# A change to a kernel

A Trainium2 kernel in raw Bass. Each change is traced through the code before it is run; then its result is given, and at the end why.

## The inputs

From the reference program:

~~~python
D_MODEL = 1024
BATCH = 1
SEQ = 256
DEPTH = 2
CHUNK = 64
Q_BLOCK = 128
HEAD_DIM = 64
A_HEADS = 8
A_KV_HEADS = 2
A_WINDOW = 128
A_WINDOW_CHUNKS = A_WINDOW // CHUNK
B_HEADS = 8
FORGET_BIAS_INIT = 2.0
C_HEADS = D_MODEL // (2 * HEAD_DIM)
A_Q = A_HEADS * HEAD_DIM
A_KV = A_KV_HEADS * HEAD_DIM
B_W = B_HEADS * HEAD_DIM
EVEN_IN = A_Q + 2 * A_KV + 3 * B_W + B_HEADS
EVEN_MIX = A_Q + B_W
C_QK = 2 * C_HEADS * HEAD_DIM
C_V = C_HEADS * 2 * HEAD_DIM
ODD_IN = 2 * C_QK + C_V
D_FF = 2816
N_EXPERTS = 8
TOP_K = 2
D_FF_EXPERT = 3584
MOE_BLOCK = 256
N_EVEN = (DEPTH + 1) // 2
N_ODD = DEPTH // 2
ALPHA = (2.0 * DEPTH) ** 0.25
BETA = (8.0 * DEPTH) ** -0.25
LN_EPS = 1e-5
RMS_EPS = 1e-5
NEG_INF = -1e30
kernel_name = "hybrid_swa_fox_diffattn_moe_deepnorm"
_drawn_inputs = setup_inputs
def setup_inputs(seed: int = 0) -> dict:
    key = jax.random.key(seed)
    ks = iter(jax.random.split(key, 32))
    def nrm(shape, scale):
        return scale * jax.random.normal(next(ks), shape, jnp.float32)
    D = D_MODEL
    return {
        "x": nrm((BATCH, SEQ, D), 1.0),
        "e_w_in": nrm((N_EVEN, D, EVEN_IN), D ** -0.5),
        "e_b_forget": FORGET_BIAS_INIT + nrm((N_EVEN, B_HEADS), 0.1),
        "e_sinks": nrm((N_EVEN, A_HEADS), 0.5),
        "e_w_out": nrm((N_EVEN, EVEN_MIX, D), BETA * EVEN_MIX ** -0.5),
        "e_ln1_g": 1.0 + nrm((N_EVEN, D), 0.02),
        "e_ln1_b": nrm((N_EVEN, D), 0.02),
        "e_w_gate": nrm((N_EVEN, D, D_FF), D ** -0.5),
        "e_w_up": nrm((N_EVEN, D, D_FF), D ** -0.5),
        "e_w_down": nrm((N_EVEN, D_FF, D), BETA * D_FF ** -0.5),
        "e_ln2_g": 1.0 + nrm((N_EVEN, D), 0.02),
        "e_ln2_b": nrm((N_EVEN, D), 0.02),
        "o_w_in": nrm((N_ODD, D, ODD_IN), D ** -0.5),
        "o_lambda_q1": nrm((N_ODD, HEAD_DIM), 0.1),
        "o_lambda_k1": nrm((N_ODD, HEAD_DIM), 0.1),
        "o_lambda_q2": nrm((N_ODD, HEAD_DIM), 0.1),
        "o_lambda_k2": nrm((N_ODD, HEAD_DIM), 0.1),
        "o_subln_g": 1.0 + nrm((N_ODD, 2 * HEAD_DIM), 0.02),
        "o_w_out": nrm((N_ODD, C_V, D), BETA * C_V ** -0.5),
        "o_ln1_g": 1.0 + nrm((N_ODD, D), 0.02),
        "o_ln1_b": nrm((N_ODD, D), 0.02),
        "o_w_router": nrm((N_ODD, D, N_EXPERTS), D ** -0.5),
        "o_w_gate": nrm((N_ODD, N_EXPERTS, D, D_FF_EXPERT), D ** -0.5),
        "o_w_up": nrm((N_ODD, N_EXPERTS, D, D_FF_EXPERT), D ** -0.5),
        "o_w_down": nrm((N_ODD, N_EXPERTS, D_FF_EXPERT, D), BETA * D_FF_EXPERT ** -0.5),
        "o_ln2_g": 1.0 + nrm((N_ODD, D), 0.02),
        "o_ln2_b": nrm((N_ODD, D), 0.02),
    }
def setup_inputs(seed=0):
    import zlib
    import numpy as np
    out = dict(_drawn_inputs(seed))
    spreads = {}
    factors = {'e_b_forget': 64.0,
     'e_sinks': 8.0,
     'o_lambda_q1': 3.264,
     'o_lambda_k1': 5.007,
     'o_lambda_q2': 3.233,
     'o_lambda_k2': 4.407,
     'o_subln_g': 7.521,
     'o_ln2_g': 7.793,
     'o_ln2_b': 7.844}
    for name, (base, spread) in spreads.items():
        noise = np.random.default_rng([zlib.crc32(name.encode()), seed]).standard_normal(out[name].shape)
        drawn = base * np.exp(spread * noise) if base else spread * noise
        out[name] = __import__('jax').numpy.asarray(drawn.astype(out[name].dtype))
    for name, factor in factors.items():
        out[name] = (out[name] * factor).astype(out[name].dtype)
    return out
~~~

## The kernel

This version passes the check below. Parts that the changes do not touch are left out, as marked.

~~~python
from contextlib import ExitStack
import numpy as np
import concourse.bass as bass
from concourse import mybir
ALU = mybir.AluOpType
ACT = mybir.ActivationFunctionType
AX_X = mybir.AxisListType.X
F32 = mybir.dt.float32
F32R = mybir.dt.float32r
I32 = mybir.dt.int32
P = 128
D = 1024
TOK = 256
TB = TOK // P
KT = D // P
# ... lines 16 to 20 left out
N_EXP = 8
# ... lines 22 to 26 left out
UNIT = 2048
FC = D_FF // 256
EC = D_FFE // 512
U_IN_E, U_OUT, U_FFN, U_IN_O = 10, 4, 3 * FC, 12
# ... lines 31 to 33 left out
K_OUT_O = K_IN_O + U_IN_O
N_DENSE = K_OUT_O + U_OUT
PER_EXP = 6 * EC
SPLIT_AHEAD = 3
N_MOE = N_EXP * PER_EXP
N_PASS1 = N_MOE + SPLIT_AHEAD
DENSE_SLOTS = 7
SLOTS = 14
assert N_DENSE % DENSE_SLOTS == 0 and PER_EXP % SLOTS == 0
assert N_DENSE % SPLIT_AHEAD == 0 and PER_EXP % SPLIT_AHEAD == 0
# ... lines 44 to 47 left out
EXP_ORDER = []
for _c in range(EC):
    EXP_ORDER += [("gate", _c, 0), ("gate", _c, 1), ("up", _c, 0), ("up", _c, 1)]
    if _c:
        EXP_ORDER += [("down", _c - 1, 0), ("down", _c - 1, 1)]
EXP_ORDER += [("down", EC - 1, 0), ("down", EC - 1, 1)]
C_ID, C_TRI, C_QS, C_IOTA, C_REV, C_TOK, C_ROW, C_END = 0, 128, 384, 388, 516, 524, 526, 534
BIAS_W = 384
B_A, B_B, B_C, B_END = 0, 384, 768, 1152
GROUPS = [("A", 0, 0), ("A", 1, 0), ("B", 0, 0), ("B", 1, 0),
          ("C", 0, 0), ("C", 1, 0), ("C", 0, 1), ("C", 1, 1)]
TR_BEFORE = [0]
# ... lines 60 to 66 stand in the diff
    if what == "down" and c + 1 < FC - 1:
        return c + 1
    return None
def slope(h):
    return 2.0 ** (-(h + 1))
def dense_slot(k):
    if k < N_DENSE:
        return k % DENSE_SLOTS, k // DENSE_SLOTS + 1
    return moe_slot(k - N_DENSE)
def moe_slot(m):
    s = (m + DENSE_SLOTS) % SLOTS
    return s, (N_DENSE // DENSE_SLOTS if s < DENSE_SLOTS else 0) + m // SLOTS + 1
# ... lines 79 to 82 left out
def trunk(nc, x_in, w_dense, w_moe, cst, bias_cst, vec_rows, sinks, b_forget, lam_rows, subln, w_router, out):
    with ExitStack() as ctx:
        def sb(name, shape, dt=F32):
            return ctx.enter_context(nc.sbuf_tensor(name, shape, dt))
        def sem(name):
            return ctx.enter_context(nc.semaphore(name))
        raw = sb("raw", [P, SLOTS * UNIT])
        whi = sb("whi", [P, SPLIT_AHEAD, UNIT], F32R)
        wlo = sb("wlo", [P, SPLIT_AHEAD, UNIT], F32R)
# ... lines 92 to 100 left out
        wr = sb("wr", [P, KT, N_EXP])
# ... lines 102 to 127 left out
        extra = raw[:, DENSE_SLOTS * UNIT:]
# ... lines 129 to 137 left out
        S = [extra[:, 6144 + 2048 * i:8192 + 2048 * i].rearrange("p (h n) -> p h n", h=8) for i in range(2)]
# ... lines 139 to 150 left out
        gb_last = raw[:, LAST_SLOT * UNIT:(LAST_SLOT + 1) * UNIT].rearrange("p (i n) -> p i n", i=2)
# ... lines 152 to 155 left out
        xo = raw[:, (LAST_SLOT + 1) * UNIT:(LAST_SLOT + 2) * UNIT].rearrange("p (t n) -> p t n", t=TB)
        bias = work[:, 0:B_END]
        xt_plain = [spare[:, 2048 - D * tb:3072 - D * tb].rearrange("p (k n) -> p k n", k=KT) for tb in range(TB)]
        sub_g = work[:, B_END:B_END + 128]
        lam_in = extra[:, 5520:5712].rearrange("p (i n) -> p i n", n=DH)
        lam_in2 = biasb[:, 0, 0:DH]
        ohot = work[:, 1024:1280].rearrange("p (t s) -> p t s", t=TB)
        def out_half(t, nn):
            return t[:, 4 - 4 * nn:8 - 4 * nn, P:TOK]
        def expert_hidden(c, f):
            if c < EC - 1:
                return hth[:, f * P:(f + 1) * P], htl[:, f * P:(f + 1) * P]
            return xth[:, f, P:TOK], xtl[:, f, P:TOK]
        def expert_hidden_all(c):
            if c < EC - 1:
                return [t[:, :].rearrange("p (k n) -> p k n", k=4) for t in (hth, htl)]
            return [t[:, 0:4, P:TOK] for t in (xth, xtl)]
        def part_bank(q):
            return ps[(2, 3, 0, 1)[q]]
        def out_bank(nn):
            return ps[5 + nn][:, :].rearrange("p (k n) -> p k n", k=4)
        rt = [spare[:, 16 * i:16 * i + 16].rearrange("p (t n) -> p t n", t=TB) for i in range(16)]
        r1 = [spare[:, 256 + 2 * i:258 + 2 * i] for i in range(9)]
        ident = con[:, C_ID:C_ID + 128]
        tri = con[:, C_TRI:C_TRI + 128]
        ones = con[:, C_TRI + 128:C_TRI + 256]
        iota = con[:, C_IOTA:C_IOTA + 128]
        revidx = con[:, C_REV:C_REV + 8]
        ps = [ctx.enter_context(nc.psum_tensor(f"ps{i}", [P, 512], F32)) for i in range(8)]
        loaded = [sem(f"loaded{i}") for i in range(SLOTS)]
        first_in = sem("first_half_unit_in")
        first_hi = sem("first_half_unit_hi_ready")
        first_lo = sem("first_half_unit_lo_ready")
# ... lines 189 to 193 left out
        hi_rdy = sem("hi_ready")
        lo_rdy = sem("lo_ready")
# ... lines 196 to 245 left out
        g0_ps = sem("first_gather_parts_in_psum")
        g0_hi = sem("first_gather_parts_hi_ready")
# ... lines 248 to 252 left out
        m_lo = sem("expert_hidden_lo")
        xr_out = sem("x_rows_written")
        y_out = sem("expert_out_rows_written")
        pick_rdy = sem("picked_rows_known")
        pick_in = sem("picked_rows_in")
        zeros_rdy = sem("zeros_ready")
        slots_zero = sem("x_slots_zeroed")
        x_to_rdy = sem("x_slot_rows_known")
        x_put = sem("x_put_to_slots")
        ix_ps = sem("slot_tokens_in_psum")
        ix_rdy = sem("slot_tokens_ready")
        ga_in = sem("gathered_rows_in")
# ... lines 265 to 270 stand in the diff
        ye_rdy = sem("expert_out_hi_ready")
        yl_rdy = sem("expert_out_lo_ready")
        sc_ps = sem("scattered_in_psum")
        sc_acc = sem("scattered_added")
        dve_self = sem("vector_chain")
        act_self = sem("scalar_chain")
        stored = sem("stored")
        y_half = sem("last_expert_out_first_half_in_psum")
        y_first = sem("last_expert_out_first_half_ready")
        tail_ps = sem("last_scattered_in_psum")
        tail_acc = sem("last_scattered_added")
        OUT_BANKS = [(0,), (1,), (2,), (3,), None, None, (0, 1), (2, 3)]
# ... lines 283 to 302 left out
        def unit(t, j):
            return t[:, j % SPLIT_AHEAD, :]
        def as_cols(t, j):
            return unit(t, j).rearrange("p (k n) -> p k n", k=KT)
        def as_rows(t, j):
            return unit(t, j).rearrange("p (k n) -> p k n", k=2)
        def as_half(t, j):
            return unit(t, j).rearrange("p (k n) -> p k n", k=4)
# ... lines 311 to 314 left out
        def _(sp):
            def load(src, s):
                sp.dma_start(raw[:, s * UNIT:(s + 1) * UNIT], src).then_inc(loaded[s], 16)
            for tb in range(TB):
                sp.dma_start(x[:, tb, :], x_in[0, tb * P:(tb + 1) * P, :]).then_inc(x_here[tb], 16)
            sp.dma_start(raw[:, 0:UNIT // 2], w_dense[0][:, 0:UNIT // 2]).then_inc(first_in, 16)
            sp.dma_start(raw[:, UNIT // 2:UNIT], w_dense[0][:, UNIT // 2:UNIT]).then_inc(loaded[0], 16)
            for k in range(1, N_DENSE):
                if k >= DENSE_SLOTS:
                    sp.wait_ge(lo_rdy, k - DENSE_SLOTS + 1)
                load(w_dense[k], dense_slot(k)[0])
            for m in range(SLOTS):
# ... lines 327 to 332 left out
                else:
                    sp.wait_ge(lo_rdy, N_DENSE + m - 2 * DENSE_SLOTS + 1)
                load(w_moe[m], moe_slot(m)[0])
            with sp.Fori(0, N_EXP - 1) as e:
                for j in range(PER_EXP):
# ... lines 338 to 340 left out
                    sp.wait_ge(lo_rdy, e * PER_EXP + (N_DENSE + j + 1))
                    load(w_moe[e * PER_EXP + (SLOTS + j)], moe_slot(SLOTS + j)[0])
            for m in range(SLOTS + (N_EXP - 1) * PER_EXP, N_MOE):
# ... lines 344 to 346 left out
                sp.wait_ge(lo_rdy, N_DENSE + m - SLOTS + 1)
                load(w_moe[m], moe_slot(m)[0])
            def store(n):
                for tb in range(TB):
                    for c, done, before in ((slice(0, 512), x_half, 6), (slice(512, D), src_rdy, 8)):
# ... lines 352 to 356 left out
            with sp.If(more > 0):
# ... lines 358 to 360 left out
                with sp.Fori(N_EXP, 2 * N_EXP - 1) as e:
                    for j in range(PER_EXP):
                        sp.wait_ge(lo_rdy, e * PER_EXP + (N_DENSE + j + 1))
                        load(w_moe[(e - N_EXP) * PER_EXP + (SLOTS + j)], moe_slot(SLOTS + j)[0])
                for m in range(SLOTS + (N_EXP - 1) * PER_EXP, N_PASS1):
                    sp.wait_ge(lo_rdy, N_DENSE + N_MOE + m - SLOTS + 1)
# ... lines 367 to 372 left out
        def _(pool):
# ... lines 374 to 381 left out
            pool.dma_start(wr[:, :, :], w_router).then_inc(tables_in, 16)
# ... lines 383 to 388 left out
            for e in range(N_EXP):
                for c in (slice(0, 512), slice(512, D)):
# ... lines 391 to 421 left out
            pool.wait_ge(lo_rdy, N_DENSE + N_MOE - SLOTS + 1)
# ... lines 423 to 425 left out
            with pool.If(more > 0):
# ... lines 427 to 429 left out
                pool.wait_ge(lo_rdy, N_DENSE + N_MOE + N_PASS1)
# ... lines 431 to 434 left out
        def _(pe):
            mm = pe.matmul
            def three(o, lh, ll, rh, rl, start, stop):
                mm(o, lh, rh, start=start, stop=False)
                mm(o, lh, rl, start=False, stop=False)
                return mm(o, ll, rh, start=False, stop=stop)
            def keep_warm(n, bank, tile=ident):
                for _ in range(n):
                    mm(ps[bank][:, 0:P], tile, tile, start=True, stop=True)
            def turn(t, tiles=range(4), wait=True):
                src = acc if t in (1, 4) else x
                for j in tiles:
                    if j == 2 and t in (2, 3, 5):
                        keep_warm(WARM_NORM, 3)
# ... lines 449 to 462 left out
                if wait:
                    turned(t, tiles[-1])
            def turned(t, i):
                pe.wait_ge(xth_rdy, 4 * t + i + 1)
                pe.wait_ge(xtl_rdy, 4 * t + i + 1)
            def to_rows(k, bank, t=None):
                h, l = as_cols(whi, k), as_cols(wlo, k)
                for b in range(2):
                    for kt in range(KT):
                        if t and (b, kt) == (0, 4):
                            turned(t, 3)
                        c = slice(b * P, b * P + P)
# ... lines 475 to 477 left out
            def to_rows_wide(k, bank, t=None):
                h, l = as_cols(whi, k), as_cols(wlo, k)
                for b in range(2):
                    for kt in range(KT):
                        if t and (b, kt) == (0, 4):
                            turned(t, 3)
                        c = slice(b * P, b * P + P)
                        mm(ps[bank + b][:, :], h[:, kt, c], xt[:, kt, :, :], start=kt == 0, stop=False)
                        r = mm(ps[bank + b][:, 0:TOK], l[:, kt, c], xth[:, kt, :], start=False, stop=kt == KT - 1)
                return r
            def to_cols(k, bank, n, blocks=range(TB)):
                h, l = as_cols(whi, k), as_cols(wlo, k)
                for tb in blocks:
                    for kt in range(KT):
                        if (k, tb, kt) == (0, 0, KT // 2):
                            pe.wait_ge(lo_rdy, 1)
                        if (k, tb, kt) == (0, 1, 0):
                            turned(0, 3)
                        t = slice(tb * P, tb * P + P)
# ... lines 497 to 499 left out
            def project(k0, kinds):
                g = 0 if k0 == 0 else 4
                seen = 0 if k0 == 0 else U_IN_E
                for i, width in enumerate(kinds):
# ... lines 504 to 508 left out
                    else:
                        pe.wait_ge(lo_rdy, k + 1)
# ... lines 511 to 523 left out
            def scores(g):
                kind, qblk, mp = GROUPS[g]
                nk = P * (qblk + 1)
                q_cols = slice(qblk * P, qblk * P + P)
# ... lines 528 to 531 left out
                for h in SCORE_ORDER:
                    rows = slice(64 * (h % 2), 64 * (h % 2) + 64)
# ... lines 534 to 541 left out
                    r = mm(bank[:, c0:c0 + nk], q, kk, start=True, stop=True)
                    if h & 2:
                        r.then_inc(s_ps, 1)
            def cumulate():
                pe.wait_ge(fg_v, 4)
                mm(ps[6][:, 0:8], tri, logf[:, 0, :], start=True, stop=True)
                mm(ps[6][:, 8:16], ones, logf[:, 0, :], start=True, stop=False)
                mm(ps[6][:, 8:16], tri, logf[:, 1, :], start=False, stop=True).then_inc(cum_ps, 1)
                o = ps[7][0:8, 0:TOK]
                mm(o[:, 0:P], logf[:, 0, :], tri, start=True, stop=True)
                mm(o[:, P:TOK], logf[:, 0, :], ones, start=True, stop=False)
                mm(o[:, P:TOK], logf[:, 1, :], tri, start=False, stop=True).then_inc(cum_ps, 1)
# ... lines 554 to 569 left out
            def values(g):
# ... lines 571 to 576 left out
                for h in range(8):
# ... lines 578 to 585 left out
                    for kt in range(qblk + 1):
# ... lines 587 to 592 left out
                        r = mm(o, PT[g][:, kt, h * P:(h + 1) * P], v, start=kt == 0, stop=kt == qblk)
                r.then_inc(o_ps, 1)
            def mix(k, tb, first, last, lh, ll, parts=range(4)):
                h, l = as_rows(whi, k), as_rows(wlo, k)
                for i in parts:
                    r2, n = (i % 2, i // 2) if last else (i // 2, i % 2)
                    c = slice(n * 512, n * 512 + 512)
# ... lines 600 to 607 left out
            def out_rows(k0, u, tb, parts=range(4)):
                pe.wait_ge(lo_rdy, k0 + u + 1)
# ... lines 610 to 612 left out
            def even_end():
# ... lines 614 to 616 left out
                turned(1, 1)
# ... lines 618 to 628 left out
                turned(1, 3)
# ... lines 630 to 632 left out
            def odd_end():
# ... lines 634 to 636 left out
                turned(4, 0)
# ... lines 638 to 640 left out
                turned(4, 1)
                out_rows(k0, 2, 0)
                turned(4, 3)
# ... lines 644 to 647 left out
                out_rows(k0, 2, 1, range(2, 4))
                out_rows(k0, 3, 1)
            def down(c, tb, k):
                h, l = hidden(c)
                mix(k, tb, c == 0, c == FC - 1,
                    lambda r2, tb: h[:, r2, tb * P:(tb + 1) * P],
                    lambda r2, tb: l[:, r2, tb * P:(tb + 1) * P])
            pe.wait_ge(zeroed, 1)
            keep_warm(WARM_START, 5, htmp[:, 0:P])
            turn(0, wait=False)
            keep_warm(WARM_FIRST, 5)
            turned(0, 1)
# ... lines 660 to 665 stand in the diff
                pe.wait_ge(lo_rdy, k + 1)
                if what == "down":
                    if c < FC - 2:
                        pe.wait_ge(f_lo, c + 1)
                        down(c, 0, k)
                        down(c, 1, k)
                    elif c == FC - 1:
                        pe.wait_ge(f_lo, c)
                        down(c - 1, 0, k - 1)
                        pe.wait_ge(f_lo, c + 1)
                        down(c, 0, k)
                        down(c - 1, 1, k - 1)
                        down(c, 1, k)
                else:
                    if c:
                        pe.wait_ge(f_gate if what == "gate" else f_up, c)
# ... lines 682 to 687 stand in the diff
            chosen = rt[10]
            def clear_part(q):
                mm(part_bank(q)[:, 0:2 * P], y[:, 0:P], y[:, 0:2 * P], start=True, stop=False)
            def gather_part(q, tb):
                for kt in (2 * q + 1, 2 * q):
                    first = q == 2 and tb == 0 and kt == 2 * q + 1
                    c = slice(0 if first else (kt % 2) * P, (kt % 2) * P + P)
                    r = mm(part_bank(q)[:, c], x[:, tb, kt * P:(kt + 1) * P],
                           work[:, 1024 - P:1024 + P] if first else ohot[:, tb, :],
                           start=first, stop=tb == TB - 1 and kt == 2 * q)
                return r
            def gather_last_part():
                for kt in (6, 7):
                    for tb in range(TB):
                        r = mm(part_bank(3)[:, (kt % 2) * P:(kt % 2) * P + P], x[:, tb, kt * P:(kt + 1) * P],
                               ohot[:, tb, :], start=tb == 0, stop=tb == TB - 1)
                return r
            def logits(tb):
# ... lines 706 to 712 stand in the diff
                        mm(ps[6][:, 0:8], tri, chosen[:, 0, :], start=True, stop=True).then_inc(pos0_ps, 1)
                r.then_inc(lg_ps, 1)
            def turn_router(tb):
                for half in range(2):
                    if half == 0:
                        pe.wait_ge(x_half, 4 + tb + 1)
                    else:
                        pe.wait_ge(src_rdy, 6 + tb + 1)
                    for i in range(4):
                        kt = 4 * half + i
                        r = pe.transpose(ps[half][:, i * P:(i + 1) * P], x[:, tb, kt * P:(kt + 1) * P], ident)
                    r.then_inc(xt_ps, 1)
            pe.wait_ge(tables_in, 2 * 16)
            turn_router(0)
            logits(0)
# ... lines 728 to 734 stand in the diff
            pe.wait_ge(oh0_rdy, 1)
            for q in range(2):
                gather_part(q, 0)
            pe.wait_ge(sel_rdy, 2)
            mm(ps[4][:, 256:264], tri, chosen[:, 1, :], start=False, stop=True).then_inc(pos_ps, 1)
            gather_part(2, 0)
            def first_gather():
                pe.wait_ge(oh_rdy, 1)
                for q in range(4):
                    r = gather_part(q, 1) if q < 3 else gather_last_part()
                    if q == 3:
# ... lines 746 to 748 left out
            def find_rows(n):
                pe.wait_ge(oh_rdy, n - (N_EXP - 3))
                for tb in range(TB):
                    r = mm(ps[7][:, 256:257], ohot[:, tb, :], con[:, C_TOK + tb:C_TOK + tb + 1],
# ... lines 753 to 760 left out
            def scatter(n, tb):
# ... lines 762 to 764 left out
                for nn in range(2):
# ... lines 766 to 769 left out
                    mm(bank[:, :], ohot_t[:, tb * P:(tb + 1) * P], out_half(xth, nn), start=True, stop=False)
                    mm(bank[:, :], ohot_t[:, tb * P:(tb + 1) * P], out_half(xtl, nn),
                       start=False, stop=True).then_inc(sc_ps, 1)
            def scatter_last(n, nn):
# ... lines 774 to 781 left out
                for tb in range(TB):
                    mm(ps[TAIL_BANKS[2 * nn + tb]][:, :], ohot_t[:, tb * P:(tb + 1) * P], out_half(xth, nn),
# ... lines 784 to 786 left out
                for tb in range(TB):
                    mm(ps[TAIL_BANKS[2 * nn + tb]][:, :], ohot_t[:, tb * P:(tb + 1) * P], out_half(xtl, nn),
                       start=False, stop=True).then_inc(tail_ps, 1)
            def expert(e, last=False, again=False):
                def hidden_t(c):
                    pe.wait_ge(m_h, e * EC + (c + 1))
                    if c == 0 and again:
                        pe.wait_ge(sc_acc, e * 4 - (4 * N_EXP - 4))
                    for i in range(4):
                        r = pe.transpose(ps[4][:, i * P:(i + 1) * P], htmp[:, i * P:(i + 1) * P], ident)
                    r.then_inc(m_tr, 1)
                def down(c, half, j, r2, n):
                    hh, hl = expert_hidden(c, 2 * half + r2)
                    cc = slice(n * 512, n * 512 + 512)
                    return three(ps[5 + n][:, :], hh, hl, as_rows(whi, j)[:, r2, cc], as_rows(wlo, j)[:, r2, cc],
# ... lines 802 to 807 stand in the diff
                    if what == "down":
                        if half == 0:
                            pe.wait_ge(m_lo, e * EC + (c + 1))
                        if c == 0 and half == 0:
                            pe.wait_ge(ye_rdy, e * 2 + 1)
                        if last and j == PER_EXP - 2:
                            for r2 in range(2):
                                r = down(c, 0, j, r2, 0)
                        elif last and j == PER_EXP - 1:
                            for r2 in range(2):
                                r = down(c, 1, j, r2, 0)
                            r.then_inc(y_half, 1)
# ... lines 820 to 827 left out
                    else:
                        bank = ps[(0 if what == "gate" else 2) + c % 2]
                        h, l = as_half(whi, j), as_half(wlo, j)
# ... lines 831 to 844 left out
                        for tb in range(TB):
                            r = pe.transpose(ps[7][:, tb * P:(tb + 1) * P], ohot[:, tb, :], ident)
                        r.then_inc(oht_ps, 1)
                    if j == 8 and again:
                        pe.wait_ge(oht_rdy, e - (N_EXP - 2))
                        find_rows(e + 1)
                    if (what, half) == ("gate", 1) and c:
                        hidden_t(c - 1)
                    if j == PER_EXP - 4:
                        hidden_t(EC - 1)
                    if j == PER_EXP - 3 and not last:
                        turn_rows(e + 1)
# ... lines 857 to 863 stand in the diff
            scatter_last(N_EXP, 1)
            pe.wait_ge(flag_rdy, 1)
            more = pe.value_load(flag[0:1, 0:1], min_val=0, max_val=1)
            with pe.If(more > 0):
                pe.wait_ge(tail_acc, 4)
                find_rows(N_EXP)
                turn_rows(N_EXP)
                with pe.Fori(N_EXP, 2 * N_EXP) as e:
                    expert(e, again=True)
                scatter_last(2 * N_EXP, 0)
                scatter_last(2 * N_EXP, 1)
            with pe.Else():
                pe.nop()
        @block.scalar
        def _(act):
            A = act.activation
            def hi(wait, used, j, slot):
# ... lines 881 to 883 left out
                A(unit(whi, j), raw[:, slot * UNIT:(slot + 1) * UNIT], ACT.Copy).then_inc(hi_rdy, 1)
            def split(k):
                s, n = dense_slot(k)
                hi(16 * n, k - SPLIT_AHEAD + 1 if k >= SPLIT_AHEAD else None, k, s)
            def splits(k):
                if k + 2 not in (K_FFN, K_IN_O, N_DENSE):
                    split(k + SPLIT_AHEAD)
            def turned(t, tiles=range(4)):
                for i in tiles:
                    tb, half, bank = tile_of(t, i)
                    act.wait_ge(xt_ps, 4 * t + i + 1)
                    A(xt_plain[tb][:, 4 * half:4 * half + 4, :] if t == 5 else
                      xth[:, 4 * half:4 * half + 4, tb * P:(tb + 1) * P],
                      ps[bank][:, :].rearrange("p (k n) -> p k n", k=4), ACT.Copy).then_inc(xth_rdy, 1)
# ... lines 898 to 900 left out
                r.then_inc(act_self, 1)
                act.wait_ge(act_self, chained[0])
            def root(i, v, n):
                A(std[:, i, 0:v.shape[1]], v, ACT.Sqrt, bias=eps[:, 0:1], scale=1.0 / n).then_inc(std_rdy, 1)
            def norm_root(n, tb):
                st = stats[:, tb, :]
                act.wait_ge(mean_rdy, 2 * n + tb + 1)
                link(A(spare[:, 1024:2048], acc[:, tb, :], ACT.Square, bias=st[:, 3:4], accum_out=st[:, 4:5]))
                root(tb, st[:, 4:5], D)
            def norm(k, n, t):
                A(stats[:, 0, 5:6], eps[:, 0:1], ACT.Sqrt)
                norm_root(n, 0)
# ... lines 913 to 920 stand in the diff
                for h in range(8):
                    A(PROB[g][:, h, 0:nk], PROB[g][:, h, 0:nk], ACT.Exp, bias=negm[:, g % 2, h:h + 1],
                      accum_out=sm[:, g % 4, h:h + 1]).then_inc(e_rdy, 1)
                if GROUPS[g][0] == "A":
                    A(den[:, g % 2, :], den[:, g % 2, :], ACT.Exp).then_inc(snk_exp, 1)
            def probs_out(g):
                n = TR_BEFORE[g]
                if g == 1:
                    act.wait_ge(bb_rdy, 1)
                if g >= 2:
                    act.wait_ge(o_ps, min(g - 1, 4))
# ... lines 932 to 946 left out
            def even_end():
                turned(1, (0, 1))
# ... lines 949 to 951 left out
                split(U_IN_E - 1 + SPLIT_AHEAD)
                turned(1, (2, 3))
# ... lines 954 to 989 left out
            turned(0, (0, 1))
            act.wait_ge(first_in, 16)
            A(whi[:, 0, 0:UNIT // 2], raw[:, 0:UNIT // 2], ACT.Copy).then_inc(first_hi, 1)
            turned(0, (2, 3))
            act.wait_ge(loaded[0], 16)
            A(whi[:, 0, UNIT // 2:UNIT], raw[:, UNIT // 2:UNIT], ACT.Copy).then_inc(hi_rdy, 1)
            split(1)
            split(2)
            for k in range(N_DENSE):
# ... lines 999 to 1029 left out
                if k == N_DENSE - 1:
# ... lines 1031 to 1034 left out
                if k not in (U_IN_E - 1, N_DENSE - 1):
# ... lines 1036 to 1051 left out
                if k == K_OUT_O - 1:
                    for tb in range(TB):
# ... lines 1054 to 1060 left out
                        turned(4, (2 * tb, 2 * tb + 1))
            split(N_DENSE - 1 + SPLIT_AHEAD)
# ... lines 1063 to 1069 left out
            def gated(e, j, c):
                act.wait_ge(w_used, e * PER_EXP + (N_DENSE + j + 1))
# ... lines 1072 to 1075 left out
            def expert(e, last=False, again=False):
                for j, (what, c, half) in enumerate(EXP_ORDER):
                    s, n = moe_slot(j + SPLIT_AHEAD)
# ... lines 1079 to 1082 left out
                    if j == PER_EXP - 1:
# ... lines 1084 to 1086 left out
                        act.wait_ge(w_used, e * PER_EXP + (N_DENSE + j + 1))
# ... lines 1088 to 1094 left out
                    if j < PER_EXP - 3 or not last:
                        hi(e * (16 * (PER_EXP // SLOTS)) + 16 * n, e * PER_EXP + (N_DENSE + j + 1), j, s)
# ... lines 1097 to 1123 left out
            with act.If(more > 0):
                for j in range(SPLIT_AHEAD):
                    s, n = moe_slot(N_MOE + j)
                    hi(16 * n, N_DENSE + N_MOE + j - SPLIT_AHEAD + 1, j, s)
# ... lines 1128 to 1137 left out
        def _(dve):
# ... lines 1139 to 1143 left out
            def lo(count, j, slot):
                dve.wait_ge(hi_rdy, count)
                dve.tensor_tensor(unit(wlo, j), raw[:, slot * UNIT:(slot + 1) * UNIT],
                                  unit(whi, j).bitcast(F32), ALU.subtract).then_inc(lo_rdy, 1)
            def split(k):
                lo(k + 1, k, dense_slot(k)[0])
            def splits(k):
                if k + 2 not in (K_FFN, K_IN_O, N_DENSE):
                    split(k + SPLIT_AHEAD)
            def turned(t, tiles=range(4)):
                for i in tiles:
                    tb, half, bank = tile_of(t, i)
                    part = (slice(None), slice(4 * half, 4 * half + 4), slice(tb * P, (tb + 1) * P))
                    dve.wait_ge(xth_rdy, 4 * t + i + 1)
                    dve.tensor_tensor(xtl[part], ps[bank][:, :].rearrange("p (k n) -> p k n", k=4),
                                      xth[part].bitcast(F32), ALU.subtract).then_inc(xtl_rdy, 1)
            def score_max(g):
# ... lines 1161 to 1167 left out
                for i, h in enumerate(SCORE_ORDER):
                    dve.wait_ge(s_ps, 4 * g + i // 2 + 1)
                    bank, c0 = score_at(h)
                    dve.tensor_tensor_reduce(
# ... lines 1172 to 1175 left out
                        op0=ALU.subtract if kind == "B" else ALU.add, op1=ALU.max,
# ... lines 1177 to 1184 left out
            def head_out(g):
# ... lines 1186 to 1194 left out
                dve.tensor_tensor(o.rearrange("p (h n) -> p h n", h=8),
                                  ps[OUT_BANKS[g][0]][:, :].rearrange("p (h n) -> p h n", h=8),
                                  r8.unsqueeze(2).to_broadcast([P, 8, DH]), ALU.mult).then_inc(o_ev, 1)
# ... lines 1198 to 1241 left out
            def even_end():
                turned(1, (0, 1))
# ... lines 1244 to 1246 left out
                split(U_IN_E - 1 + SPLIT_AHEAD)
                turned(1, (2, 3))
            def odd_end():
                head_norm(0)
                head_norm_end(0)
                turned(4, (0, 1))
                split(K_OUT_O - 1 + SPLIT_AHEAD)
                head_norm(1)
                head_norm_end(1)
                turned(4, (2, 3))
# ... lines 1257 to 1259 left out
            def norm_sum(k, n, tb):
                for h in range(2):
# ... lines 1262 to 1267 left out
                    c = slice(h * 512, h * 512 + 512)
# ... lines 1269 to 1273 left out
            def norm_end(n, tb, roots, gb):
# ... lines 1275 to 1281 left out
                for c, done in ((slice(0, 512), x_half), (slice(512, D), src_rdy)):
                    dve.scalar_tensor_tensor(out=x[:, tb, c], in0=x[:, tb, c], scalar=std[:, tb, 0:1],
                                             in1=gb[:, 1, c], op0=ALU.mult, op1=ALU.add).then_inc(done, 1)
            def norm(k, n, roots, t):
# ... lines 1286 to 1289 left out
                if k < N_DENSE - 1:
                    turned(t)
                    split(k - 1 + SPLIT_AHEAD)
# ... lines 1293 to 1295 left out
            turned(0, (0, 1))
            for part, ready, done in ((slice(0, UNIT // 2), first_hi, first_lo), (slice(UNIT // 2, UNIT), hi_rdy, lo_rdy)):
                dve.wait_ge(ready, 1)
                dve.tensor_tensor(wlo[:, 0, part], raw[:, part], whi[:, 0, part].bitcast(F32), ALU.subtract).then_inc(done, 1)
                if ready is first_hi:
                    turned(0, (2, 3))
            split(1)
            split(2)
            for k in range(N_DENSE):
# ... lines 1305 to 1310 left out
                if K_FFN <= k < K_IN_O:
# ... lines 1312 to 1323 left out
                    if n is not None:
                        h, l = hidden(n)
                        dve.wait_ge(f_hi, n + 1)
                        dve.tensor_tensor(l, gate_sum, h.bitcast(F32), ALU.subtract).then_inc(f_lo, 1)
                if k == K_IN_O - 1:
                    norm(k, 1, 2, 3)
                if k == N_DENSE - 1:
                    norm(k, 2, 6, 5)
                if k == 5:
                    dve.wait_ge(cum_in, 16)
                    for h in range(8):
                        for b in range(TB):
                            c = slice(P * b, P * b + P * (b + 1))
                            r = dve.scalar_tensor_tensor(
                                out=biasb[:, h, c], in0=cum_all[:, h, 0:P * (b + 1)],
                                scalar=cumtok[:, b, h:h + 1], in1=bias[:, B_B + P * b:B_B + P * b + P * (b + 1)],
                                op0=ALU.subtract, op1=ALU.subtract)
                    r.then_inc(bb_rdy, 1)
                    dve.wait_ge(bb_rdy, 1)
                if k not in (U_IN_E - 1, K_OUT_O - 1, N_DENSE - 1):
                    splits(k)
                if k == 1:
# ... lines 1346 to 1352 left out
                    link(dve.tensor_tensor(lam[:, 2:3], lam[:, 1:2], lam[:, 0:1], ALU.subtract))
# ... lines 1354 to 1365 left out
                    link(dve.tensor_tensor(fz[:, 5, :], fz[:, 2, :], fz[:, 5, :], ALU.subtract))
# ... lines 1367 to 1372 left out
                    dve.tensor_tensor(logf[:, :, :], fz[:, 8, :].rearrange("p (t n) -> p t n", t=TB),
                                      fz[:, 7, :].rearrange("p (t n) -> p t n", t=TB), ALU.subtract).then_inc(fg_v, 1)
                if k == 3:
                    dve.wait_ge(tables_in, 2 * 16)
                    dve.wait_ge(cum_ps, 1)
                    link(dve.tensor_copy(cumtok[:, :, :], ps[6][:, 0:16].rearrange("p (t n) -> p t n", t=TB)))
                if k == U_IN_E - 1:
                    even_end()
                if k == K_IN_O + 8:
                    combine(6)
                if k == K_IN_O + 9:
                    combine(7)
                if k == K_OUT_O - 1:
# ... lines 1386 to 1391 stand in the diff
                link(dve.tensor_reduce(m[:, tb:tb + 1], src, AX_X, ALU.max))
                link(dve.scalar_tensor_tensor(out=c[:, tb, :], in0=src, scalar=m[:, tb:tb + 1], in1=revidx,
                                              op0=ALU.is_equal, op1=ALU.mult))
                link(dve.tensor_reduce(k1[:, tb:tb + 1], c[:, tb, :], AX_X, ALU.max))
            for tb in range(TB):
                dve.wait_ge(lg_ps, tb + 1)
                lg = ps[4 + tb][:, 0:N_EXP]
                pick_top(tb, lg, r1[0], eq, r1[4])
                link(dve.tensor_scalar(oh1[:, tb, :], eq[:, tb, :], r1[4][:, tb:tb + 1], None, ALU.is_equal))
                link(dve.scalar_tensor_tensor(out=lg2[:, tb, :], in0=oh1[:, tb, :], scalar=-BIG, in1=lg,
                                              op0=ALU.mult, op1=ALU.add))
                pick_top(tb, lg2[:, tb, :], r1[1], cand, r1[5])
# ... lines 1404 to 1409 stand in the diff
                    dve.tensor_scalar(ohot[:, 0, :], iota, 1.0, pos[:, 0, 0:1], ALU.add, ALU.is_equal).then_inc(oh0_rdy, 1)
            dve.tensor_tensor(r1[2], r1[1], r1[0], ALU.subtract).then_inc(top_v, 1)
            dve.memset(gates[:, :, 0:1], 0.0)
            dve.memset(posm[:, :, 16:17], -1.0)
            dve.wait_ge(sel_rdy, 2)
            dve.wait_ge(pos_ps, 1)
            link(dve.tensor_tensor(pos[:, 1, :], ps[4][:, 256:264], chosen[:, 1, :], ALU.mult))
            dve.tensor_scalar(ohot[:, 1, :], iota, 1.0, pos[:, 1, 0:1], ALU.add, ALU.is_equal).then_inc(oh_rdy, 1)
            def slot_rows():
                link(dve.tensor_scalar(g1o, pos, P + 0.5, 4096.0, ALU.is_gt, ALU.mult))
                link(dve.tensor_tensor(g1o, g1o, pos, ALU.add))
                link(dve.tensor_tensor(g1o, g1o, con[:, C_ROW:C_ROW + N_EXP].unsqueeze(1).to_broadcast([P, TB, 8]), ALU.add))
                link(dve.tensor_tensor(oh2, chosen, oh1, ALU.subtract))
# ... lines 1423 to 1427 left out
            def expert_out_lo(n, last):
                for nn in range(2):
                    dve.wait_ge(ye_rdy, 2 * n + (nn + 2))
                    r = dve.tensor_tensor(out_half(xtl, nn), out_bank(nn), out_half(xth, nn).bitcast(F32), ALU.subtract)
                    if nn == 1:
                        r.then_inc(yl_rdy, 1)
                    elif last:
                        r.then_inc(y_first, 1)
                        scattered_last(N_EXP, 0)
            def one_hot(n, e):
                for tb in range(TB):
                    r = dve.tensor_scalar(ohot[:, tb, :], iota, posm[:, tb, bass.ds(e, 1)], None, ALU.is_equal)
                r.then_inc(oh_rdy, 1)
            def gathered(n):
                dve.wait_ge(ga_hi, n + 1)
                for q in range(2):
# ... lines 1444 to 1450 stand in the diff
                    o = acc[:, tb, nn * 512:(nn + 1) * 512]
                    dve.wait_ge(sc_ps, n * 4 - (4 * N_EXP - (i + 1)))
                    dve.scalar_tensor_tensor(out=o, in0=ps[7 if i % 2 == 0 else 4][:, :],
                                             scalar=gates[:, tb, bass.ds(n, 1)], in1=o,
                                             op0=ALU.mult, op1=ALU.add).then_inc(sc_acc, 1)
            def scattered_last(n, nn):
                for tb in range(TB):
                    o = acc[:, tb, nn * 512:(nn + 1) * 512]
                    dve.wait_ge(tail_ps, 4 * (n // N_EXP - 1) + 2 * nn + tb + 1)
                    dve.scalar_tensor_tensor(out=o, in0=ps[TAIL_BANKS[2 * nn + tb]][:, :],
                                             scalar=gates[:, tb, n:n + 1], in1=o, op0=ALU.mult, op1=ALU.add,
# ... lines 1462 to 1465 left out
            def hidden_lo(e, c):
                dve.wait_ge(m_hi, e * EC + (c + 1))
                h, l = expert_hidden_all(c)
                dve.tensor_tensor(l, ps[4][:, :].rearrange("p (k n) -> p k n", k=4), h.bitcast(F32),
                                  ALU.subtract).then_inc(m_lo, 1)
# ... lines 1471 to 1476 left out
            def expert(e, last=False, again=False):
                for j, (what, c, half) in enumerate(EXP_ORDER):
# ... lines 1479 to 1492 left out
                    if j < PER_EXP - 3 or not last:
                        lo(e * PER_EXP + (N_DENSE + j + SPLIT_AHEAD + 1), j, moe_slot(j + SPLIT_AHEAD)[0])
# ... lines 1495 to 1502 left out
                        dve.wait_ge(ix_ps, e - (N_EXP - 2))
                        dve.tensor_copy(slot_tok[:, :], ps[7][:, 256:257]).then_inc(ix_rdy, 1)
                    if (what, half) == ("gate", 1) and c:
                        hidden_lo(e, c - 1)
                    if j == PER_EXP - 3 and not last:
                        gathered(e + 1)
            for q in range(4):
                if q < 3:
                    dve.wait_ge(g0_hi, q + 1)
                else:
                    dve.wait_ge(ga_hi, 1)
# ... lines 1514 to 1521 stand in the diff
            dve.tensor_reduce(r1[8][0:1, 0:1], ps[7][0:1, 0:8], AX_X, ALU.max)
            slot_rows()
            def gates_and_rows(step):
                if step == 0:
                    dve.wait_ge(top_s, 1)
                    link(dve.tensor_scalar(posm[:, :, 8:16], pos, -1.0 - P, None, ALU.add))
                    link(dve.tensor_scalar(r1[6], r1[3], 1.0, None, ALU.add))
                if step == 1:
                    link(dve.reciprocal(r1[6], r1[6]))
                    link(dve.tensor_tensor(r1[7], r1[3], r1[6], ALU.mult))
                    link(dve.tensor_tensor(g1o, oh1, over(r1[6]), ALU.mult))
# ... lines 1533 to 1556 left out
            def last_norm(n):
# ... lines 1558 to 1566 left out
                for tb in range(TB):
                    dve.wait_ge(std_rdy, 2 * n + 2 + tb + 1)
                    link(dve.reciprocal(std[:, tb, 0:1], std[:, tb, 0:1]))
                    for c, done in ((slice(0, 512), x_half), (slice(512, D), src_rdy)):
# ... lines 1571 to 1579 left out
            with dve.If(more > 0):
# ... lines 1581 to 1585 left out
                for j in range(SPLIT_AHEAD):
                    lo(N_DENSE + N_MOE + j + 1, j, moe_slot(N_MOE + j)[0])
# ... lines 1588 to 1616 left out
def col_units(w):
    n = w.shape[1] // 256
    return w.reshape(KT, P, n, 256).transpose(2, 1, 0, 3).reshape(n, P, UNIT)
def row_units(w):
    n = w.shape[0] // 256
    return w.reshape(n, 2, P, D).transpose(0, 2, 1, 3).reshape(n, P, UNIT)
def dense_stream(e_w_in, e_w_out, e_w_gate, e_w_up, e_w_down, o_w_in, o_w_out):
# ... lines 1624 to 1631 left out
    part = {"gate": gate, "up": up, "down": down}
    ffn = np.stack([part[what][c] for what, c in FFN_ORDER])
    return np.concatenate([col_units(np.concatenate(cols, axis=1)), row_units(e_w_out), ffn,
                           col_units(o_w_in)[[0, 1, 4, 5, 2, 3, 6, 7, 8, 9, 10, 11]], row_units(o_w_out)])
def expert_stream(w_gate, w_up, w_down):
    out = np.empty((N_MOE + SPLIT_AHEAD, P, UNIT), w_gate.dtype)
    for e in range(N_EXP):
        for j, (what, c, half) in enumerate(EXP_ORDER):
# ... lines 1640 to 1645 left out
            out[e * PER_EXP + j] = u.transpose(1, 0, 2).reshape(P, UNIT)
    out[N_MOE:] = out[:SPLIT_AHEAD]
# ... lines 1648 to 1676 left out
~~~

## The check

Each version is built for the chip and then run in the instruction-level simulator with its race detector on. The run must end, and the outputs must be finite and agree with the reference within bounds. A version can fail by a data race, a semaphore race, a deadlock, NaN or inf, wrong values, a read of memory that it has not written, or a refusal by the build. The simulator fills memory that was never written with NaN and refuses most reads of bytes that still belong to an earlier tile. The race detector takes semaphore waits and drains, with what follows from them, as order. Queue order serves between TensorE's matmuls and transposes, except in the row-tile case below; on another engine it does not order a compute instruction's write after an earlier compute instruction's read, whatever the distance. It also counts as data races, when nothing orders them, two engines on one PSUM bank and 32-partition quadrant, reads included; two matmuls from different row tiles of one tiling mode into one bank and quadrant; and two Pool instructions in which different Q7 cores both read or both write the same 16 partitions, the cores being counted from each operand's start partition. A wait on an engine's compute instruction covers its earlier compute instructions. Most reads of SBUF or PSUM bytes last written under another tensor's name are refused, padding included.

## Change 1, to the kernel above

~~~diff
--- before.py
+++ after.py
@@ -60,7 +60,8 @@
 for _kind, _qblk, _map in GROUPS:
     TR_BEFORE.append(TR_BEFORE[-1] + (2 * (_qblk + 1) if _kind != "C" or _map == 1 else 0))
 WARM_START, WARM_FIRST, WARM_NORM = 9, 4, 12
-WARM_ROUTE = (2, 4)
+WARM_ROUTE = 2
+WARM_TURN = 4
 def hidden_after(what, c):
     if what == "up" and c in (0, FC - 1):
         return c
@@ -265,6 +266,7 @@
         ga_ps = sem("gathered_in_psum")
         ga_hi = sem("gathered_hi")
         ga_lo = sem("gathered_lo")
+        ga_left = sem("gathered_first_half_lo")
         oh_rdy = sem("onehot_ready")
         oht_ps = sem("onehot_t_in_psum")
         oht_rdy = sem("onehot_t_ready")
@@ -660,6 +662,7 @@
             project(0, [256] + 7 * [None] + [256, 256])
             even_end()
             turn(2, wait=False)
+            keep_warm(WARM_TURN, 6)
             turned(2, 2)
             for i, (what, c) in enumerate(FFN_ORDER):
                 k = K_FFN + i
@@ -682,6 +685,7 @@
                     r = to_rows_wide(k, 0 if what == "gate" else 2, 2 if i == 0 else None)
                     r.then_inc(w_used, 1)
             turn(3, wait=False)
+            keep_warm(WARM_TURN, 6)
             turned(3, 2)
             project(K_IN_O, 8 * [None] + 4 * [256])
             odd_end()
@@ -706,7 +710,8 @@
                 for kt in range(KT):
                     if kt % 4 == 0:
                         pe.wait_ge(xth_rdy, 4 * 5 + 2 * tb + kt // 4 + 1)
-                    r = mm(ps[4 + tb][:, 0:N_EXP], xt_plain[tb][:, kt, :], wr[:, kt, :],
+                    r = mm(ps[4 + tb][:, 0:P].rearrange("p (r n) -> p r n", n=N_EXP), xt_plain[tb][:, kt, :],
+                           wr[:, kt, :].unsqueeze(1).to_broadcast([P, P // N_EXP, N_EXP]),
                            start=kt == 0, stop=kt == KT - 1)
                     if tb == 1 and kt == 5:
                         pe.wait_ge(sel_rdy, 1)
@@ -728,7 +733,7 @@
             pe.wait_ge(ye_rdy, 1)
             clear_part(0)
             clear_part(1)
-            keep_warm(WARM_ROUTE[0], 1)
+            keep_warm(WARM_ROUTE, 1)
             turn_router(1)
             logits(1)
             mm(ps[4][:, 256:264], ones, chosen[:, 0, :], start=True, stop=False)
@@ -802,6 +807,8 @@
                                  c == 0 and half == 0 and r2 == 0, c == EC - 1 and half == 1 and r2 == 1)
                 for j, (what, c, half) in enumerate(EXP_ORDER):
                     if j == 0:
+                        pe.wait_ge(ga_left, e + 1)
+                    if j == 1:
                         pe.wait_ge(ga_hi, e + 1)
                         pe.wait_ge(ga_lo, e + 1)
                     pe.wait_ge(lo_rdy, e * PER_EXP + (N_DENSE + j + 1))
@@ -857,7 +864,6 @@
             first_gather()
             mm(ps[7][0:1, 0:8], ones[:, 0:1], chosen[:, 0, :], start=True, stop=False)
             mm(ps[7][0:1, 0:8], ones[:, 0:1], chosen[:, 1, :], start=False, stop=True).then_inc(cnt_ps, 1)
-            keep_warm(WARM_ROUTE[1], 5)
             with pe.Fori(0, N_EXP - 1) as e:
                 expert(e)
             expert(N_EXP - 1, True)
@@ -913,8 +919,12 @@
                 if t == 5:
                     turned(t, (0, 1))
                 norm_root(n, 1)
-                turned(t, (2, 3) if t == 5 else range(4))
-                split(k - 1 + SPLIT_AHEAD)
+                if t == 5:
+                    split(k - 1 + SPLIT_AHEAD)
+                    turned(t, (2, 3))
+                else:
+                    turned(t)
+                    split(k - 1 + SPLIT_AHEAD)
             def exps(g):
                 act.wait_ge(neg_rdy, g + 1)
                 nk = P * (GROUPS[g][1] + 1)
@@ -1386,6 +1396,12 @@
                     odd_end()
             eq, cand, oh1, lg2, oh2, g1o, g2o, chosen, pos = (rt[i] for i in (1, 2, 3, 4, 5, 6, 7, 10, 11))
             rev_b = revidx.unsqueeze(1).to_broadcast([P, TB, 8])
+            def second_unit_lo(part):
+                j, s = N_DENSE + 1, dense_slot(N_DENSE + 1)[0]
+                dve.wait_ge(hi_rdy, j + 1)
+                c = slice(part * (UNIT // 2), (part + 1) * (UNIT // 2))
+                return dve.tensor_tensor(unit(wlo, j)[:, c], raw[:, s * UNIT:(s + 1) * UNIT][:, c],
+                                         unit(whi, j)[:, c].bitcast(F32), ALU.subtract)
             def over(a):
                 return a.unsqueeze(2).to_broadcast([P, TB, 8])
             def pick_top(tb, src, m, c, k1):
@@ -1404,6 +1420,7 @@
                 dve.scalar_tensor_tensor(out=chosen[:, tb, :], in0=cand[:, tb, :], scalar=r1[5][:, tb:tb + 1],
                                          in1=oh1[:, tb, :], op0=ALU.is_equal, op1=ALU.add).then_inc(sel_rdy, 1)
                 if tb == 0:
+                    second_unit_lo(0)
                     dve.wait_ge(sel_rdy, 1)
                     dve.wait_ge(pos0_ps, 1)
                     link(dve.tensor_tensor(pos[:, 0, :], ps[6][:, 0:8], chosen[:, 0, :], ALU.mult))
@@ -1444,7 +1461,7 @@
                     part = (slice(None), slice(4 * q, 4 * q + 4), slice(0, P))
                     r = dve.tensor_tensor(xtl[part], ps[1 + 2 * q][:, :].rearrange("p (k n) -> p k n", k=4),
                                           xth[part].bitcast(F32), ALU.subtract)
-                r.then_inc(ga_lo, 1)
+                    r.then_inc(ga_left if q == 0 else ga_lo, 1)
             def scattered(n, tb):
                 for nn in range(2):
                     i = 2 * tb + nn
@@ -1514,8 +1531,9 @@
                 part = (slice(None), slice(2 * q, 2 * q + 2), slice(0, P))
                 r = dve.tensor_tensor(xtl[part], part_bank(q)[:, 0:2 * P].rearrange("p (k n) -> p k n", k=2),
                                       xth[part].bitcast(F32), ALU.subtract)
-            r.then_inc(ga_lo, 1)
-            split(N_DENSE - 2 + SPLIT_AHEAD)
+                if q % 2:
+                    r.then_inc(ga_left if q == 1 else ga_lo, 1)
+            second_unit_lo(1).then_inc(lo_rdy, 1)
             split(N_DENSE - 1 + SPLIT_AHEAD)
             dve.tensor_scalar(posm[:, :, 0:8], pos, -1.0, None, ALU.add)
             dve.wait_ge(cnt_ps, 1)
~~~

### Trace

1. The hunks in order.
   - `WARM_ROUTE` becomes the scalar 2; `WARM_TURN = 4` is new.
   - New semaphore `ga_left`.
   - `keep_warm(WARM_TURN, 6)` after `turn(2)` and after `turn(3)`: PSUM bank 6, columns 0:128.
   - `logits`: the output becomes `ps[4 + tb][:, 0:128]` viewed [128, 16, 8], with `wr` broadcast over 16.
   - `keep_warm(WARM_ROUTE, 1)`: same bank, new index form.
   - PE `expert`: j == 0 waits `ga_left`; the `ga_hi`/`ga_lo` waits move to j == 1.
   - `keep_warm(WARM_ROUTE[1], 5)` is removed.
   - ACT `norm`: for t == 5 the split precedes `turned(t, (2, 3))`.
   - DVE: `second_unit_lo` defined, half 0 called in the tb == 0 routing, half 1 after the first gather in place of `split(N_DENSE - 2 + SPLIT_AHEAD)`.
   - DVE `gathered` and the first-gather loop increment `ga_left` at the midpoint and `ga_lo` at the end.

2. Bank 6 warm-ups. Could they strike bank 6 while an engine still reads it? `turn(2)` transposes x, whose last blocks follow `norm_end` on the vector queue, after the sums that read projection banks. A wait on a vector instruction covers its earlier ones, so those readers are finished. Whether `tile_of` names bank 6 for t = 2 or 3 is in left-out lines. The operands are `ident` against itself with start and stop set, finite values. Nothing printed makes this fail.

3. Widened logits. The rhs is [128, 16, 8] with a zero step, 128 elements; the output is 128 contiguous fp32 words, 512 bytes, inside a 2 KiB bank. Both matmul operands are fp32 in SBUF, as before. Does it cover `ps[4][:, 256:264]`? Columns 0:128 do not reach 256, and `logits(0)` comes before the pos matmuls. `lg` reads columns 0:8, the first replica, so the value is unchanged. `first_mm` already cleared the whole bank. DVE reads bank 4 for tb = 0 before its `sel_rdy` increment, and PE waits `sel_rdy` 1 inside `logits(1)` before the next bank 4 write. That closes.

4. Split counts. Which units are left for after routing? DVE `splits(k)` does k + 3 unless k + 2 is K_FFN, K_IN_O or N_DENSE. At k = N_DENSE - 3 it does unit N_DENSE. At k = N_DENSE - 2 it skips, and the norm at k = N_DENSE - 1 does not split. So `lo_rdy` stands at N_DENSE + 1 before routing, and units N_DENSE + 1 and N_DENSE + 2 remain. After the change, half 0 of unit N_DENSE + 1 has no increment, half 1 has one, giving N_DENSE + 2; the later split gives N_DENSE + 3. The totals are unchanged.

5. Does `second_unit_lo(0)` hang or overwrite early? It waits `hi_rdy` N_DENSE + 2. ACT now issues that split before `turned(5, (2, 3))`, and the split waits `w_used` for unit N_DENSE - 2, whose matmuls precede the norm. So ACT reaches it without needing `turn_router(1)`, on the printed lines. The same `w_used` chain frees the `wlo` slot. SP reloads raw slot 8 only after `lo_rdy` N_DENSE + 2, which follows half 1 and, by the wait, half 0.

6. Data needed at j = 0. `EXP_ORDER[0]` is ("gate", 0, 0), a unit of four k-tiles, 0 to 3. In `gathered`, q = 0 covers tiles 0 to 3, after `ga_hi` n + 1; in the first gather, q = 0 and 1 cover them, after `g0_hi` 1 and 2. So operands for tiles 0 to 3 are complete when `ga_left` increments. For half 1, j == 1 still waits `ga_hi` and `ga_lo`. The counts run one per expert: `ga_left` 1 at e = 0, 2 at e = 1, 8 at e = 7.

7. Banks at j = 0. The matmul target is `bank = ps[(0 if what == "gate" else 2) + c % 2]`, so j = 0 writes bank 0. For e ≥ 1, `gathered` reads `ps[1 + 2 * q]`, banks 1 and 3. Bank 0 is not among them, and up c = 0 (bank 2) and gate c = 1 (bank 1) come after j = 1. Later experts are clear.

8. The first gather has another layout: `ps[(2, 3, 0, 1)[q]]`, so q = 0 is bank 2, q = 1 bank 3, q = 2 bank 0, q = 3 bank 1. Is bank 0 still being read when expert 0 starts? The DVE loop at q = 1 does `r.then_inc(ga_left if q == 1 else ga_lo, 1)`, so `ga_left` is 1 after reading banks 2 and 3. Then q = 2 waits `g0_hi` 3 and reads `part_bank(2)[:, 0:256]`, bank 0, for tiles 4 and 5. Only q = 3 increments `ga_lo`.

9. PE side at e = 0: after `first_gather()` come two matmuls on `ps[7]`, then `expert(0)`. At j = 0 it waits `ga_left` ≥ 1 and `lo_rdy` ≥ N_DENSE + 1. By step 4 the second was already met before routing. It then writes bank 0 with the gate product. Formerly `ga_lo` ≥ 1 stood here and covered the q = 2 read. Now neither wait orders the q = 2 DVE read before this write; the ACT read making the high half of q = 2 is also not covered by `ga_left`, since DVE had only waited `g0_hi` 2 by then.

10. Could another printed wait save it? `ye_rdy` and `m_lo` are on the down branch, and `hidden_t` runs only for c ≥ 1. Lines 831 to 844 after the bank choice are left out; a guard on earlier gate banks there is not seen. The Trainium skill's PSUM page says a matmul write and a VectorE read of the same bank and quadrant at once raise a collision, with no arbitration, even in differing columns. Both accesses span all 128 partitions. If the write landed first, the low half of tiles 4 and 5 would come from gate sums.

11. Remaining: removing the bank 5 warm-up drops no wait. `posm` and `cnt_ps` still follow the DVE splits.

12. Weighing: the operand split by halves, the counts and the slots hold. The first-gather bank 0 is written at j = 0 with only `ga_left` waited, while the q = 2 lo subtraction reads bank 0 later in the vector queue. That unordered pair is on the first expert of every run, independent of values, and is expected to be reported as a data race before any output comparison. The only reserve is an unseen wait in left-out lines.

Verdict before the run: it fails with a data race (chance of passing: 10 in 100).

### Result

The version failed with a data race.

~~~text
PsumBankConflict: PSUM bank conflict (core 0): PE WRITE(ps0) and the earlier Activation READ(ps0) both use PSUM bank 0, partitions 0-31, and nothing orders them: the earlier instruction is Activation instruction #306 and engine PE is only synchronized with Activation instructions through #305.
Prior Instruction I-6992 : ACT Activation wait:S[first_gather_parts_in_psum]>=3 out=[dt.float32r@xt_set+2048:[[4096, 128], [512, 2], [1, 128]]] in=[dt.float32@ps0_set:[[512, 128], [1, 256]], 0, 1, 0] func=ActivationFunctionType.Copy  update:S[first_gather_parts_hi_ready]++1
Current Instruction I-4271 :  PE Matmult wait:S[lo_ready]>=R[PE_tmp_4268] out=[dt.float32@ps0_set:[[512, 128], [1, 512]]] in=[dt.float32r@whi_set:[[6144, 128], [1, 512]], dt.float32r@xt_set:[[4096, 128], [1, 128]]] start_tensor_calc=True stop_tensor_calc=False tile_size=(128, 128) tile_position=(0, 0) 
~~~

## Trying a fix

Step 9 found it: `ps0` is `part_bank(2)`, Activation #306 (I-6992) is its q = 2 read, and `ga_left` at q = 1 reaches only #305. A repair can order both q = 2 reads before I-4271; moving that increment to q = 2 does so, keeping q = 3 overlapped.

~~~diff
--- before.py
+++ after.py
@@ -1532,6 +1532,6 @@
                 r = dve.tensor_tensor(xtl[part], part_bank(q)[:, 0:2 * P].rearrange("p (k n) -> p k n", k=2),
                                       xth[part].bitcast(F32), ALU.subtract)
-                if q % 2:
-                    r.then_inc(ga_left if q == 1 else ga_lo, 1)
+                if q > 1:
+                    r.then_inc(ga_left if q == 2 else ga_lo, 1)
             second_unit_lo(1).then_inc(lo_rdy, 1)
             split(N_DENSE - 1 + SPLIT_AHEAD)
~~~

The vector queue waits `g0_hi` 3 before its q = 2 subtraction, so `ga_left` 1 now covers the scalar read and the vector read of bank 0. Bank 1 is still guarded by `ga_lo` at j == 1. One increment of each semaphore remains, so counts hold for all experts and the second pass. The remaining risk is a second race in the moved DVE splits or left-out lines, which looks small. Chance of passing: 88 in 100.

The patched version passed the check.

The pass confirms that `ga_left` after part 2 orders both reads of bank 0 before expert 0's first product, and that the counts hold; the patched version was not run on a chip. It cures the fault. The cost is part of an overlap: expert 0's first product now also waits for part 2, whose tiles 4 and 5 it does not use. The overlap with part 3 and that of the later experts stay.

## Why change 1 failed

The rule that decides the case is in the check and in the Trainium skill's PSUM page: two engines on one bank and quadrant need an order, reads included, even when their columns differ. Before the change, the waits for `ga_hi` and `ga_lo` at j == 0 covered every part of the first gather. The page reports a hardware error, with wrong reads, when such accesses overlap, so the result on a chip could be wrong too; that was not run.

The trace in hindsight. Steps 8 and 9 decided it, and they hold. Step 9 leads with the vector read, as does step 12, but it also names the ScalarE read, which is the one in the message. Recounts agree: parts in banks 2, 3, 0, 1; `lo_rdy` at N_DENSE + 1 before routing; raw slot 8 for unit N_DENSE + 1.

Step 10 left lines 831 to 844 open; the result shows that nothing there orders the ScalarE read. Step 2 left open whether `tile_of` names bank 6; the patched version keeps those warm-ups and passes the simulator. Step 5 partly rests on left-out lines of ScalarE's `norm` calls; the patched version keeps that order and passes as well.

To carry over. When a wait is split so that a consumer may start after half of its operands, check the bank its matmul writes against the banks that the other half is still read from, separately for a first round with its own bank layout.
